# A change to a kernel

A Trainium2 kernel in raw Bass. Each change is traced through the code before it is run; then its result is given, and at the end why.

## The inputs

From the reference program:

~~~python
D_MODEL = 2048
BATCH = 1
SEQ = 256
DEPTH = 1
CHUNK = 64
Q_BLOCK = 128
MLA_HEADS = 8
MLA_Q_LORA = 512
MLA_KV_LORA = 256
MLA_NOPE = 128
MLA_ROPE = 64
MLA_V = 128
ROPE_THETA = 10000.0
FOX_HEADS = 8
FOX_HEAD_DIM = 128
D_FF = 4 * D_MODEL
EPS = 1e-6
OFF_CQ = 0
OFF_CKV = OFF_CQ + MLA_Q_LORA
OFF_KR = OFF_CKV + MLA_KV_LORA
OFF_FQ = OFF_KR + MLA_ROPE
OFF_FK = OFF_FQ + FOX_HEADS * FOX_HEAD_DIM
OFF_FV = OFF_FK + FOX_HEADS * FOX_HEAD_DIM
OFF_FF = OFF_FV + FOX_HEADS * FOX_HEAD_DIM
OFF_G = OFF_FF + FOX_HEADS
D_IN = OFF_G + 2 * D_MODEL
kernel_name = "hybrid_mla_fox_gated_block"
_drawn_inputs = setup_inputs
def setup_inputs(seed: int = 0) -> dict:
    key = jax.random.key(seed)
    ks = jax.random.split(key, 20)
    f32 = jnp.float32
    def w(k, shape, fan_in):
        return jax.random.normal(k, shape, f32) * (fan_in ** -0.5)
    def gain(k, shape):
        return 1.0 + 0.02 * jax.random.normal(k, shape, f32)
    return {
        "x": jax.random.normal(ks[0], (BATCH, SEQ, D_MODEL), f32),
        "attn_norm": gain(ks[1], (DEPTH, D_MODEL)),
        "w_in": w(ks[2], (DEPTH, D_MODEL, D_IN), D_MODEL),
        "fox_f_bias": jax.random.uniform(ks[3], (DEPTH, FOX_HEADS), f32, 1.0, 6.0),
        "q_norm": gain(ks[4], (DEPTH, MLA_Q_LORA)),
        "w_uq": w(ks[5], (DEPTH, MLA_Q_LORA, MLA_HEADS * (MLA_NOPE + MLA_ROPE)), MLA_Q_LORA),
        "kv_norm": gain(ks[6], (DEPTH, MLA_KV_LORA)),
        "w_ukv": w(ks[7], (DEPTH, MLA_KV_LORA, MLA_HEADS * (MLA_NOPE + MLA_V)), MLA_KV_LORA),
        "w_mla_branch": w(ks[8], (DEPTH, MLA_HEADS * MLA_V, D_MODEL), MLA_HEADS * MLA_V),
        "w_fox_branch": w(ks[9], (DEPTH, FOX_HEADS * FOX_HEAD_DIM, D_MODEL), FOX_HEADS * FOX_HEAD_DIM),
        "w_out": w(ks[10], (DEPTH, D_MODEL, D_MODEL), D_MODEL),
        "mlp_norm": gain(ks[11], (DEPTH, D_MODEL)),
        "w_up": w(ks[12], (DEPTH, D_MODEL, D_FF), D_MODEL),
        "w_down": w(ks[13], (DEPTH, D_FF, D_MODEL), D_FF),
        "final_norm": gain(ks[14], (D_MODEL,)),
    }
def setup_inputs(seed=0):
    import zlib
    import numpy as np
    out = dict(_drawn_inputs(seed))
    spreads = {}
    factors = {'attn_norm': 8.0, 'q_norm': 8.0, 'kv_norm': 8.0, 'mlp_norm': 9.471, 'final_norm': 7.739}
    for name, (base, spread) in spreads.items():
        noise = np.random.default_rng([zlib.crc32(name.encode()), seed]).standard_normal(out[name].shape)
        drawn = base * np.exp(spread * noise) if base else spread * noise
        out[name] = __import__('jax').numpy.asarray(drawn.astype(out[name].dtype))
    for name, factor in factors.items():
        out[name] = (out[name] * factor).astype(out[name].dtype)
    return out
~~~

## The kernel

This version passes the check below. Parts that the changes do not touch are left out, as marked.

~~~python
import math
from contextlib import ExitStack
import numpy as np
import concourse.bass as bass
from concourse import mybir
F32 = mybir.dt.float32
F32R = mybir.dt.float32r
ALU = mybir.AluOpType
ACT = mybir.ActivationFunctionType
AX = mybir.AxisListType
P = 128
D = 2048
T = 256
TB = T // P
CHUNK = 64
HEADS = 8
DH = 128
ROPE = 64
# ... lines 19 to 22 left out
KT = D // P
# ... lines 24 to 31 left out
SLABS, COLS = 4, 256
# ... lines 33 to 36 left out
FOX_SCALE = 1.0 / math.sqrt(DH)
MLA_SCALE = 1.0 / math.sqrt(DH + ROPE)
MASKED = -3.0e38
FF = ROPE
class Stage:
    def __init__(self, name, groups, units):
        self.name, self.groups, self.units = name, groups, units
        self.g0 = self.u0 = 0
# ... lines 45 to 61 left out
    for part in range(MLP_PARTS):
# ... lines 63 to 66 left out
        s.g0, s.u0 = g, u
# ... lines 68 to 70 left out
STAGES, N_GROUPS, N_UNITS = make_stages()
S = {s.name: s for s in STAGES}
assert N_UNITS % RING == 0
def make_due():
    due = [[] for _ in range(N_UNITS)]
    for s in STAGES:
        lead = RING if s.units > 1 else RING - 1
        for g in range(s.groups):
            last = s.u0 + (g // 2 if s.units == 0.5 else (g + 1) * s.units - 1)
            due[min(last + lead, N_UNITS - 1)].append((s, g))
    return due
DUE = make_due()
C_IDENT = 0
C_MASK_FOX = C_IDENT + P
# ... lines 85 to 92 stand in the diff
C_EPS = C_RIGHT_N + HEADS
C_COUNT = C_EPS + 1
G_ATTN = 0
G_Q = G_ATTN + KT
# ... lines 97 to 100 left out
G_COUNT = G_FBIAS + 1
def constants():
# ... lines 103 to 110 left out
    half = ROPE // 2
    inv = np.float32(1.0) / np.power(np.float32(ROPE_THETA),
                                     np.arange(0, ROPE, 2, dtype=np.float32) / np.float32(ROPE))
# ... lines 114 to 120 stand in the diff
        c[copy(n), C_LEFT + (0 if n >= 2 else 1)] = 1.0
        if n < 2:
            c[copy(n), C_RIGHT_M:C_RIGHT_M + HEADS] = -np.eye(HEADS)
# ... lines 124 to 127 left out
def program(nc, stream, x_t, consts, gains, out_t):
    sbuf0 = (nc.sbuf_base + 511) // 512 * 512
    kib = 1024
    def at(name, offset, *shape, dt=F32):
        return nc.alloc_sbuf_tensor_at(name, [P, *shape], dt, offset=sbuf0 + offset)
    raw = at("raw", 0, RING, SLABS, COLS)
    hl = at("hl", 16 * kib, RING, SLABS, 2, COLS, dt=F32R)
    H = 48 * kib
    o_fox = at("o_fox", H, HEADS, 2, T, dt=F32R)
    resid = at("resid", H, KT, T)
    o = H + 16 * kib
    cst = at("cst", o, C_COUNT)
    gain = at("gain", o + 8 * kib, G_COUNT)
# ... lines 141 to 150 stand in the diff
    x_hl = at("x_hl", A, KT, 2, T, dt=F32R)
    qn = at("qn", A, HEADS, T)
    kn = at("kn", A + 8 * kib, HEADS, T)
    v_mla = at("v_mla", A + 16 * kib, TB, HEADS * DH)
    qr = at("qr", A + 24 * kib, HEADS // 2, T)
    m_hl = at("m_hl", A, KT, 2, T, dt=F32R)
    B = A + 32 * kib
    fq = at("fq", B, HEADS, T)
    fk = at("fk", B + 8 * kib, HEADS, T)
    v_fox = at("v_fox", B + 16 * kib, TB, HEADS * DH)
    cq_hl = at("cq_hl", B + 24 * kib, KQ, 2, T, dt=F32R)
    o_mla = at("o_mla", B, HEADS, 2, T, dt=F32R)
# ... lines 163 to 169 stand in the diff
    gate = at("gate", C, 2 * KT, T)
    cq_z = at("cq_z", C, KQ, T)
# ... lines 172 to 178 left out
    ff_a = at("ff_a", C + 20 * kib, T)
    ff_b = at("ff_b", C + 21 * kib, T)
    ff_c = at("ff_c", C + 22 * kib, T)
    ff_hi = at("ff_hi", C + 23 * kib, T, dt=F32R)
    final_gain = at("final_gain", C, KT, T)
    final = at("final", C + 16 * kib, KT, T)
    hn_hl = at("hn_hl", C, KT, 2, T, dt=F32R)
    E = C + 32 * kib
    ckv_hl = at("ckv_hl", E, KKV, 2, T, dt=F32R)
    k_rope = at("k_rope", E + 4 * kib, 2, T)
# ... lines 189 to 195 stand in the diff
    ctx = ExitStack()
    with ctx:
        sem = lambda name: ctx.enter_context(nc.semaphore(name))
        bank = ctx.enter_context(nc.psum_tensor("bank", [P, 8, 512], F32))
# ... lines 200 to 202 left out
        halves_used = sem("halves_used")
        group_low = sem("group_low")
        group_out = sem("group_out")
        consts_in = sem("consts_in")
        gains_in = sem("gains_in")
# ... lines 208 to 214 stand in the diff
        tree = sem("tree")
# ... lines 216 to 229 stand in the diff
        bias_ready = sem("bias_ready")
        scored = sem("scored")
# ... lines 232 to 238 left out
        o_split = sem("o_split")
        gate_done = sem("gate_done")
        full_ready = sem("full_ready")
        full_hi = sem("full_hi")
        full_split = sem("full_split")
        relu_ready = sem("relu_ready")
        resid_done = sem("resid_done")
        resid_squared = sem("resid_squared")
        resid_summed = sem("resid_summed")
# ... lines 248 to 256 left out
        FULL0 = {"y_mla": 0}
        for i in range(MLP_PARTS):
            FULL0[f"up{i}"] = S["y_mla"].groups + i * FF_GROUPS
        X_NORM, Q_NORM, KV_NORM, MLP_NORM, LAST_NORM = range(5)
        NORMED0 = {Q_NORM: 0, KV_NORM: KQ // 2}
# ... lines 262 to 267 stand in the diff
                    body(g, g)
                return
            if (last - first) % 2:
                body(first, first)
                first += 1
# ... lines 273 to 275 left out
            elif last > first:
                with eng.Fori(0, (last - first) // 2) as i:
                    body(i * 2 + first, first)
                    body(i * 2 + (first + 1), first + 1)
        def slots_of(stage, g, j):
            if stage.units == 0.5:
                return [(stage.u0 + g // 2, (stage.u0 + j // 2) % RING)]
            n = stage.units
# ... lines 284 to 290 stand in the diff
                    if stage.units == 0.5 and j % 2:
                        return
# ... lines 293 to 296 left out
                first = LOOP_FROM.get(stage.name, 0)
# ... lines 298 to 301 left out
                if stage.name in ("cq", "fq", "y_fox"):
                    first = stage.groups
                last = stage.groups - (2 if stage is STAGES[-1] else 0)
                for g in range(min(first, stage.groups)):
                    turn(g, g)
                if first < last:
                    run(eng, stage, first, last, turn)
                    first = last
# ... lines 310 to 316 stand in the diff
        @block.sync
        def _(sp):
            for n in range(RING):
                sp.dma_start(x_in[:, 4 * n:4 * n + 4], x_t[:, 4 * n:4 * n + 4]).then_inc(x_loaded[n], 16)
                sp.dma_start(raw[:, n], stream[n]).then_inc(unit_loaded[n], 16)
            with sp.Fori(1, N_UNITS // RING) as turn:
                for k in range(RING):
                    sp.wait_ge(unit_split, turn * RING + (k + 1 - RING))
                    sp.dma_start(raw[:, k], stream[bass.ds(turn * RING + k, 1)].rearrange("a p s c -> p (a s) c"))\
                      .then_inc(unit_loaded[k], 16)
            for i in range(KT // 2):
                sp.wait_ge(final_done, i + 1)
                sp.dma_start(out_t[:, 2 * i:2 * i + 2], final[:, 2 * i:2 * i + 2]).then_inc(stored, 16)
# ... lines 330 to 342 stand in the diff
            nc.gpsimd.memset(right[:].bitcast(F32), 0.0).then_inc(zeroed, 1)
            for g in range(2):
                pool.wait_ge(qr_swapped, g + 1)
                table = lambda c: cst[:, c:c + T].unsqueeze(1).broadcast_to([P, 2, T])
                nc.gpsimd.tensor_tensor(qr_swap[:, g], qr_swap[:, g], table(C_SIN), ALU.mult).then_inc(pool_step, 1)
                nc.gpsimd.tensor_tensor(qr_z[:, g], qr_z[:, g], table(C_COS), ALU.mult).then_inc(pool_step, 1)
# ... lines 349 to 371 stand in the diff
                    pe.wait_ge(unit_split, n + 1)
                    slabs = range(SLABS)
                    if stage.units == 0.5:
                        slabs = range(2 * (j % 2), 2 * (j % 2) + 2)
                    if ready is not None:
                        ready(ui)
                    for s in slabs:
                        for sub in range(2 if narrow else 1):
                            x = moving(k)
                            first, end = k == 0, k == k_tiles - 1
                            for b in range(1 if narrow else 2):
                                ps = bank[:, b0 + b]
                                at_ = P * (sub if narrow else b)
                                if values:
# ... lines 386 to 388 left out
                                    last = nc.tensor.matmul(ps[:, T:], x[:, 1, tok], hl[:, slot, s, 0],
                                                            start=False, stop=end)
                                else:
                                    nc.tensor.matmul(ps, hl[:, slot, s, 0, at_:at_ + P],
                                                     x.rearrange("p h t -> p (h t)"), start=first, stop=False)
                                    last = nc.tensor.matmul(ps[:, T:], hl[:, slot, s, 1, at_:at_ + P], x[:, 0],
                                                            start=False, stop=end)
                            k += 1
                        if s % 2:
                            last.then_inc(halves_used, 1)
                assert k == k_tiles
            def x_ready(ui):
                pe.wait_ge(x_split, ui + 1)
            def x_ready_then_sum(ui):
# ... lines 403 to 412 stand in the diff
                    group(stage, g, j, lambda k: tile[:, k], k_tiles, **kw)
                run(pe, stage, first, last, body)
            def scores(i, branch):
                done = i + 4 * (branch == "mla")
                if done:
                    pe.wait_ge(max_ready, done)
# ... lines 419 to 422 left out
                for hh in range(2):
                    h = 2 * i + hh
                    for qs, ks, c0 in ((slice(0, P), slice(0, P), 0), (slice(P, T), slice(0, T), P)):
                        dst = bank[:, 4 + hh, c0:c0 + ks.stop]
# ... lines 427 to 467 left out
            plain(S["cq"], x_hl, KT, last=1, ready=x_ready)
            plain(S["cq"], x_hl, KT, first=1, ready=x_ready_then_sum)
            plain(S["ckv"], x_hl, KT)
# ... lines 471 to 483 stand in the diff
            attend(S["gates"], x_hl, KT, "fox")
            plain(S["gates"], x_hl, KT, first=8)
            pe.wait_ge(norm_split, KQ + KKV)
            plain(S["uq_nope"], cq_hl, KQ)
            plain(S["uq_rope"], cq_hl, KQ)
            plain(S["ukv_k"], ckv_hl, KKV)
            plain(S["ukv_v"], ckv_hl, KKV, values=True)
            pe.wait_ge(group_out, S["ukv_k"].g0 + S["ukv_k"].groups)
            pe.wait_ge(o_split, HEADS // 2)
            attend(S["y_fox"], o_fox, HEADS, "mla")
            def mla_ready(ui):
                pe.wait_ge(o_split, HEADS // 2 + 2 * (ui + 1))
            plain(S["y_mla"], o_mla, HEADS, ready=mla_ready)
            def merged_ready(ui):
                pe.wait_ge(full_split, 2 * (ui + 1))
            plain(S["w_out"], m_hl, KT, ready=merged_ready)
            for i in range(MLP_PARTS):
# ... lines 501 to 513 stand in the diff
                act.wait_ge(unit_loaded[slot], (n - slot) * (16 // RING) + 16)
                if not isinstance(n, int) or n >= RING:
                    units_free(n)
                nc.scalar.activation(hl[:, slot, :, 0], raw[:, slot], ACT.Copy).then_inc(unit_hi, 1)
            def units_free(n):
                act.wait_ge(halves_used, n * 2 - 2 * (RING - 1))
            def low_half(stage, g, j):
                b0 = pair_of(stage, j)
                act.wait_ge(halves_used, halves_until(stage, g))
                if stage.g0 + j >= 2:
                    act.wait_ge(group_out, g + (stage.g0 - 1))
                scale = {"fq": FOX_SCALE, "uq_nope": MLA_SCALE, "uq_rope": MLA_SCALE}.get(stage.name, 1.0)
                n = 1 if stage.name == "krff" else 2
                nc.scalar.activation(part[:, (stage.g0 + j) % 2, 0:n], bank[:, b0:b0 + n, T:], ACT.Copy,
# ... lines 528 to 534 stand in the diff
                nc.scalar.activation(sq[:], resid[:, bass.ds(2 * g, 2)], ACT.Square).then_inc(resid_squared, 1)
            def resid_gain(g, dst, gcol, done):
                for b in range(2):
                    nc.scalar.activation(dst(bass.ds(2 * g + b, 1)), resid[:, bass.ds(2 * g + b, 1)], ACT.Copy,
                                         scale=gain[:, bass.ds(2 * g + (gcol + b), 1)]).then_inc(done, 1)
            def norm_his(norm, kt, src, dst, gcol):
                for k in range(kt):
                    if k % 2 == 0:
                        act.wait_ge(normed, NORMED0[norm] + k // 2 + 1)
                    nc.scalar.activation(dst[:, k, 0], src[:, k], ACT.Copy,
                                         scale=gain[:, gcol + k:gcol + k + 1]).then_inc(norm_hi, 1)
# ... lines 546 to 560 left out
            def out_hi(i):
                dst = o_fox if i < 4 else o_mla
                act.wait_ge(mixed, i + 1)
                h = 2 * (i % 4)
                nc.scalar.activation(dst[:, h:h + 2, 0], bank[:, 6].rearrange("p (h t) -> p h t", h=2),
                                     ACT.Copy).then_inc(o_hi, 1)
            def attention_step(step, pair0):
                if step == -1:
                    exps(pair0)
                elif step % 2 == 0:
                    prob_t_copy(pair0 + step // 2)
                    if step < 6:
# ... lines 573 to 593 stand in the diff
                if name == "cq" and g == 0:
                    act.wait_ge(consts_in, 16)
                    root(X_NORM, 4, D)
                low_half(stage, g, j)
                if name == "ckv":
                    act.wait_ge(scaled, S["krff"].g0)
                    nc.scalar.activation(cq_sq[:], cq_z[:], ACT.Square).then_inc(squares_ready, 1)
                    nc.scalar.activation(ckv_sq[:], ckv_z[:], ACT.Square).then_inc(squares_ready, 1)
                elif name == "fq" and g == 0:
                    root(Q_NORM, 4, Q_LORA)
# ... lines 604 to 616 stand in the diff
                    attention_step(g, 0)
                elif name == "gates":
                    act.wait_ge(scaled, g + stage.g0)
# ... lines 620 to 622 left out
                elif name == "uq_nope" and g == 0:
                    act.wait_ge(scaled, S["gates"].g0 + S["gates"].groups)
                    sigmoids(S["gates"].groups - 1)
                elif name == "ukv_v" and g == stage.groups - 1:
                    attention_step(-1, 4)
# ... lines 628 to 643 stand in the diff
        @block.vector
        def _(dve):
            steps = [0]
            def then_wait(ins):
                steps[0] += 1
                ins.then_inc(vec_step, 1)
                dve.wait_ge(vec_step, steps[0])
            def unit_to_lo(n, slot):
                dve.wait_ge(unit_hi, n + 1)
                nc.vector.tensor_tensor(hl[:, slot, :, 1], raw[:, slot], hl[:, slot, :, 0].bitcast(F32),
                                        ALU.subtract).then_inc(unit_split, 1)
            def high_half(stage, g, j):
# ... lines 656 to 668 stand in the diff
                final_dst = dst
                if name in FROM_X:
                    dst = total
                if name in ("fq", "uq_nope", "uq_rope"):
                    scale = FOX_SCALE if name == "fq" else MLA_SCALE
                    ins = nc.vector.scalar_tensor_tensor(dst, high, scale, low, ALU.mult, ALU.add)
                else:
                    ins = nc.vector.tensor_tensor(dst, high, low, ALU.add)
                ins.then_inc(group_out, 1)
                if name not in FROM_X:
                    return
                summed(stage, g)
# ... lines 681 to 687 stand in the diff
                    ins = nc.vector.tensor_tensor(final_dst, total, rstd_both(X_NORM), ALU.mult)
                ins.then_inc(scaled, 1)
                dve.wait_ge(scaled, g + (stage.g0 + 1))
            def rstd_both(norm):
# ... lines 692 to 703 stand in the diff
                dve.wait_ge(normed, NORMED0[norm] + kt // 2)
                for k in range(kt):
                    dve.wait_ge(norm_hi, SPLIT0[norm] + k + 1)
                    nc.vector.scalar_tensor_tensor(dst[:, k, 1], tmp[:, k], gain[:, gcol + k:gcol + k + 1],
                                                   dst[:, k, 0].bitcast(F32), ALU.mult,
                                                   ALU.subtract).then_inc(norm_split, 1)
            def sum_resid_squares(stage, g, i):
                n = g + (RESID0[stage.name] - (i * S["down0"].groups) + 1)
                dve.wait_ge(resid_squared, n)
                nc.vector.tensor_tensor(sq_sum[:, i], sq_sum[:, i], sq[:], ALU.add).then_inc(resid_summed, 1)
                dve.wait_ge(resid_summed, n)
# ... lines 715 to 718 left out
            def rotate_keys():
                r = slice(0, ROPE)
                then_wait(swap_halves(kr_swap, kr_z, ROPE))
                then_wait(nc.vector.tensor_tensor(kr_swap[r], kr_swap[r], cst[r, C_SIN:C_SIN + T], ALU.mult))
                then_wait(nc.vector.tensor_tensor(kr_z[r], kr_z[r], cst[r, C_COS:C_COS + T], ALU.mult))
                then_wait(nc.vector.tensor_tensor(k_rope[r, 0], kr_z[r], kr_swap[r], ALU.add))
                nc.vector.tensor_copy(k_rope[ROPE:, 1], k_rope[r, 0]).then_inc(rope_ready, 1)
            def forget_logits():
                f = slice(FF, P)
                then_wait(nc.vector.tensor_scalar(ff_a[f], kr_z[f], gain[f, G_FBIAS:G_FBIAS + 1], None, ALU.add))
                then_wait(nc.vector.scalar_tensor_tensor(ff_b[f], ff_a[f], -1.0, ff_a[f], ALU.mult, ALU.max))
                nc.vector.tensor_scalar(ff_a[f], ff_a[f], 0.0, None, ALU.min).then_inc(ff_abs, 1)
                dve.wait_ge(ff_abs, 1)
            def forget_sums():
# ... lines 733 to 739 stand in the diff
                nc.vector.tensor_tensor(ff_b[f], ff_c[f], hi, ALU.subtract)
                then_wait(nc.vector.tensor_scalar(ff_a[f], hi, cst[f, C_PART:C_PART + 1], None, ALU.mult))
                then_wait(nc.vector.scalar_tensor_tensor(ff_c[f], ff_b[f], cst[f, C_PART + 1:C_PART + 2], ff_a[f],
                                                         ALU.mult, ALU.add))
                then_wait(nc.vector.tensor_scalar(left[f], ff_c[f], cst[f, C_LEFT:C_LEFT + 1],
                                                  cst[f, C_LEFT + 1:C_LEFT + 2], ALU.mult, ALU.add))
            def bias_factor(i):
# ... lines 747 to 749 left out
                for hh in range(2):
                    h = 2 * i + hh
                    ins = nc.vector.tensor_scalar(right[f, hh], ff_c[f], cst[f, C_RIGHT_M + h:C_RIGHT_M + h + 1],
# ... lines 753 to 775 left out
            def out_lo(i):
                dst = o_fox if i < 4 else o_mla
                dve.wait_ge(o_hi, i + 1)
                h = 2 * (i % 4)
                nc.vector.tensor_tensor(dst[:, h:h + 2, 1], bank[:, 6].rearrange("p (h t) -> p h t", h=2),
                                        dst[:, h:h + 2, 0].bitcast(F32), ALU.subtract).then_inc(o_split, 1)
            def attention_step(step, pair0):
# ... lines 783 to 785 left out
                elif step % 2 == 0:
                    if step < 6:
                        maxima(pair0 + step // 2 + 1)
# ... lines 789 to 815 stand in the diff
                nc.vector.tensor_tensor(resid[:, two], resid[:, two], zsum[:], ALU.add).then_inc(resid_done, 1)
                dve.wait_ge(resid_done, g + (RESID0[stage.name] + 1))
                if stage.name == "w_out":
                    for b in range(2):
                        one = bass.ds(2 * g + b, 1)
                        dve.wait_ge(resid_hi, g * 2 + (b + 1))
                        ins = nc.vector.scalar_tensor_tensor(
                            hn_hl[:, one, 1], resid[:, one], gain[:, bass.ds(2 * g + (G_MLP + b), 1)],
                            hn_hl[:, one, 0].bitcast(F32), ALU.mult, ALU.subtract)
                    ins.then_inc(resid_split, 1)
# ... lines 826 to 844 stand in the diff
                    nc.vector.tensor_tensor(x_sq[:, k - 1], x_sq[:, k - 1], x_sq[:, k], ALU.add).then_inc(tree, 1)
                    if k == 3:
                        dve.wait_ge(tree, 2)
                        nc.vector.tensor_tensor(x_sq[:, 0], x_sq[:, 0], x_sq[:, 2],
                                                ALU.add).then_inc(squares_ready, 1)
            def take(stage, g, j):
# ... lines 851 to 873 stand in the diff
                    attention_step(-1, 0)
                elif name == "gates" and j < 8:
                    attention_step(g, 0)
                elif name == "uq_rope":
                    swap_queries(g)
# ... lines 879 to 899 stand in the diff
    at = [0]
    def columns(w, k_first=0, k_count=None):
        k_count = w.shape[0] // P if k_count is None else k_count
        w = w[k_first * P:(k_first + k_count) * P]
        groups = w.shape[1] // COLS
# ... lines 905 to 919 left out
    for first in (OFF_FQ, OFF_FK, OFF_FV):
# ... lines 921 to 959 left out
~~~

## The check

Each version is built for the chip and then run in the instruction-level simulator with its race detector on. The run must end, and the outputs must be finite and agree with the reference within bounds. A version can fail by a data race, a semaphore race, a deadlock, NaN or inf, wrong values, a read of memory that it has not written, or a refusal by the build. The simulator fills memory that was never written with NaN and refuses most reads of bytes that still belong to an earlier tile.

## Change 1, to the kernel above

~~~diff
--- before.py
+++ after.py
@@ -85,8 +85,8 @@
 C_MASK_MLA = C_MASK_FOX + 3 * P
 C_COS = C_MASK_MLA + 3 * P
 C_SIN = C_COS + T
-C_ONES = C_SIN + T
-C_PART = C_ONES + T
+C_ONE = C_SIN + T
+C_PART = C_ONE + 1
 C_LEFT = C_PART + 2
 C_RIGHT_M = C_LEFT + 2
 C_RIGHT_N = C_RIGHT_M + HEADS
@@ -114,7 +114,7 @@
     angle = (inv[p % half][:, None] * np.arange(T, dtype=np.float32)[None, :]).astype(np.float32)
     c[:, C_COS:C_COS + T] = np.cos(angle)
     c[:, C_SIN:C_SIN + T] = np.where(p % ROPE < half, -1.0, 1.0)[:, None] * np.sin(angle)
-    c[:, C_ONES:C_ONES + T] = 1.0
+    c[:, C_ONE] = 1.0
     copy = lambda n: slice(FF + n * HEADS, FF + (n + 1) * HEADS)
     for n in range(4):
         c[copy(n), C_PART + n % 2] = 1.0
@@ -141,10 +141,10 @@
     cols = at("cols", o + 8 * kib + 512, 4, 4)
     part = at("part", o + 9 * kib, 2, 2, T)
     zsum = at("zsum", o + 13 * kib, 2, T)
-    std = at("std", o + 15 * kib, 2, T)
+    pair_sum = at("pair_sum", o + 13 * kib, 2, 2, T)
     prob = at("prob", o + 19 * kib, 2, 3, P)
     prob_t = at("prob_t", o + 22 * kib, 2, 3, P)
-    full = at("full", o + 19 * kib, 2, T)
+    full = at("full", o + 19 * kib, 2, 2, T)
     relu = at("relu", o + 17 * kib, 2, T)
     assert C_COUNT * 4 <= 8 * kib and G_COUNT * 4 <= 512
     A = o + 25 * kib
@@ -163,7 +163,6 @@
     qr_z = at("qr_z", B + 16 * kib, 2, 2, T)
     qr_swap = at("qr_swap", B + 20 * kib, 2, 2, T)
     x_sq = at("x_sq", B, 4, 4, T)
-    x_gain = at("x_gain", B + 16 * kib, KT, T)
     u_hl = at("u_hl", A, D_FF // P // MLP_PARTS, 2, T, dt=F32R)
     C = B + 32 * kib
     x_in = at("x_in", C, KT, T)
@@ -189,7 +188,8 @@
     left = at("left", E + 6 * kib, T, dt=F32R)
     right = at("right", E + 7 * kib, 2, T, dt=F32R)
     rstd = at("rstd", E + 9 * kib, 5, T)
-    rstd_col = at("rstd_col", E + 14 * kib, TB)
+    std_col = at("std_col", E + 14 * kib, 5, TB)
+    rstd_col = at("rstd_col", E + 14 * kib + 64, 5, TB)
     sq = at("sq", E + 15 * kib, 2, T)
     sq_sum = at("sq_sum", E + 17 * kib, 2, 2, T)
     assert sbuf0 + E + 21 * kib <= nc.sbuf_usable_end, (sbuf0 + E + 21 * kib, nc.sbuf_usable_end)
@@ -208,7 +208,6 @@
         x_loaded = [sem(f"x_loaded{i}") for i in range(4)]
         resid_in = sem("resid_in")
         zeroed = sem("zeroed")
-        x_gained = sem("x_gained")
         x_hi = sem("x_hi")
         x_split = sem("x_split")
         x_squared = sem("x_squared")
@@ -216,14 +215,15 @@
         squares_ready = sem("squares_ready")
         squares_summed = sem("squares_summed")
         std_done = sem("std_done")
+        rstd_col_done = sem("rstd_col_done")
+        rstd_spread = sem("rstd_spread")
         rstd_ready = sem("rstd_ready")
-        rstd_turned = sem("rstd_turned")
         scaled = sem("scaled")
         normed = sem("normed")
         norm_hi = sem("norm_hi")
         norm_split = sem("norm_split")
         rope_ready = sem("rope_ready")
-        weighted = sem("weighted")
+        pair_used = sem("pair_used")
         ff_exp = sem("ff_exp")
         ff_ln = sem("ff_ln")
         ff_abs = sem("ff_abs")
@@ -262,6 +262,7 @@
         SPLIT0 = {Q_NORM: 0, KV_NORM: KQ}
         RESID0 = {"w_out": 0, "down0": S["w_out"].groups, "down1": 2 * S["w_out"].groups}
         FROM_X = ("cq", "ckv", "krff", "fq", "fk", "fv", "gates")
+        SHORT0, SHORT_GROUPS = S["uq_nope"].g0, S["y_fox"].g0 - S["uq_nope"].g0
         def run(eng, stage, first, last, body):
             if 2 * stage.units % RING:
                 for g in range(first, last):
@@ -284,7 +285,7 @@
             return [(g * n + (stage.u0 + k), (stage.u0 + j * n + k) % RING) for k in range(n)]
         def unit_index(stage, g, k):
             return stage.u0 + g // 2 if stage.units == 0.5 else stage.u0 + g * stage.units + k
-        LOOP_FROM = {"fk": 2, "gates": 10, "up0": 2}
+        LOOP_FROM = {"fk": 2, "gates": 10, "y_mla": 3, "up0": 2}
         def walk(eng, split, take):
             for stage in STAGES:
                 def turn(g, j, stage=stage):
@@ -310,7 +311,18 @@
                 for g in range(first, stage.groups):
                     turn(g, g)
         def pair_of(stage, j):
+            n = stage.g0 + j - SHORT0
+            if 0 <= n < SHORT_GROUPS:
+                return 2 * (n % 4)
             return 2 * ((stage.g0 + j) % 2)
+        def wait_for_banks(pe, stage, g, j):
+            n = stage.g0 + j - SHORT0
+            if 2 <= n < 4:
+                pe.wait_ge(o_split, HEADS // 2)
+            elif 4 <= n < SHORT_GROUPS:
+                pe.wait_ge(group_out, g + (stage.g0 - 3))
+            elif stage.g0 + j >= 2:
+                pe.wait_ge(group_out, g + (stage.g0 - 1))
         def halves_until(stage, g):
             halves = int(2 * stage.units)
             return g * halves + (int(2 * stage.u0) + halves)
@@ -330,13 +342,8 @@
             sp.wait_ge(stored, 16 * (KT // 2))
         @block.gpsimd
         def _(pool):
+            pool.wait_ge(x_loaded[2], 16)
             pool.dma_start(cst[:], consts).then_inc(consts_in, 16)
-            pool.wait_ge(gains_in, 16)
-            for i in range(4):
-                q = slice(4 * i, 4 * i + 4)
-                pool.wait_ge(x_loaded[i], 16)
-                g4 = gain[:, G_ATTN + 4 * i:G_ATTN + 4 * i + 4].unsqueeze(2).broadcast_to([P, 4, T])
-                nc.gpsimd.tensor_tensor(x_gain[:, q], x_in[:, q], g4, ALU.mult).then_inc(x_gained, 1)
             nc.gpsimd.memset(sq_sum[:], 0.0).then_inc(zeroed, 1)
             nc.gpsimd.memset(k_rope[:], 0.0).then_inc(zeroed, 1)
             nc.gpsimd.memset(left[:].bitcast(F32), 0.0).then_inc(zeroed, 1)
@@ -349,23 +356,48 @@
                 pool.wait_ge(pool_step, 2 * (g + 1))
                 nc.gpsimd.tensor_tensor(qr[:, 2 * g:2 * g + 2], qr_z[:, g], qr_swap[:, g],
                                         ALU.add).then_inc(rope_ready, 1)
+            pool.wait_ge(gate_done, S["gates"].groups)
+            for g in range(S["y_fox"].groups):
+                gs = slice(KT + 2 * g, KT + 2 * g + 2)
+                pool.wait_ge(group_out, S["y_fox"].g0 + g + 1)
+                nc.gpsimd.tensor_tensor(gate[:, gs], gate[:, gs], pair_sum[:, g % 2], ALU.mult).then_inc(pair_used, 1)
             pool.wait_ge(halves_used, halves_until(S["y_fox"], S["y_fox"].groups - 1))
             pool.dma_start(resid[:], x_t).then_inc(resid_in, 16)
+            done = S["y_fox"].groups
+            pool.wait_ge(pair_used, done)
+            for g in range(S["y_mla"].groups):
+                pool.wait_ge(group_out, S["y_mla"].g0 + g + 1)
+                gs = slice(2 * g, 2 * g + 2)
+                nc.gpsimd.tensor_tensor(gate[:, gs], gate[:, gs], pair_sum[:, g % 2], ALU.mult).then_inc(pair_used, 1)
+                pool.wait_ge(pair_used, done + g + 1)
+                if g >= 2:
+                    pool.wait_ge(full_split, g - 1)
+                nc.gpsimd.tensor_tensor(full[:, g % 2], gate[:, gs], gate[:, KT + 2 * g:KT + 2 * g + 2],
+                                        ALU.add).then_inc(full_ready, 1)
         @block.tensor
         def _(pe):
             def norm_sum(norm, b, tiles):
-                if norm in (MLP_NORM, LAST_NORM):
-                    pe.wait_ge(resid_summed, (norm - MLP_NORM + 1) * S["w_out"].groups)
-                else:
+                if norm == MLP_NORM:
+                    pe.wait_ge(resid_summed, S["w_out"].groups)
+                elif norm != LAST_NORM:
                     pe.wait_ge(squares_ready, norm + 1)
-                for i, tile in enumerate(tiles):
-                    last = nc.tensor.matmul(bank[:, b, 0:T], cst[:, C_ONES:C_ONES + P], tile,
-                                            start=i == 0, stop=i == len(tiles) - 1)
+                for tb in range(TB):
+                    for i, tile in enumerate(tiles):
+                        if norm == LAST_NORM and tb == 0 and i in (0, 2):
+                            pe.wait_ge(resid_summed, 2 * S["w_out"].groups - 1 + i // 2)
+                        last = nc.tensor.matmul(bank[:, b, T + tb:T + tb + 1], tile[:, tb * P:tb * P + P],
+                                                cst[:, C_ONE:C_ONE + 1], start=i == 0, stop=i == len(tiles) - 1)
                 last.then_inc(squares_summed, 1)
+            def spread(norm, b):
+                pe.wait_ge(rstd_col_done, norm + 1)
+                for tb in range(TB):
+                    last = nc.tensor.matmul(bank[:, b, tb * P:tb * P + P],
+                                            rstd_col[:, norm, tb:tb + 1].broadcast_to([P, P]),
+                                            cst[:, C_IDENT:C_IDENT + P], start=True, stop=True)
+                last.then_inc(rstd_spread, 1)
             def group(stage, g, j, moving, k_tiles, values=False, narrow=False, ready=None):
                 b0 = pair_of(stage, j)
-                if stage.g0 + j >= 2:
-                    pe.wait_ge(group_out, g + (stage.g0 - 1))
+                wait_for_banks(pe, stage, g, j)
                 k = 0
                 units = slots_of(stage, g, j)
                 for ui, (n, slot) in enumerate(units):
@@ -403,10 +435,19 @@
                 if ui == 2:
                     pe.wait_ge(consts_in, 16)
                     norm_sum(X_NORM, 4, [x_sq[:, 0, k] for k in range(4)])
+                elif ui == 3:
+                    spread(X_NORM, 4)
+            def spread_q_kv(ui):
+                if ui == 3:
+                    spread(Q_NORM, 4)
+                    spread(KV_NORM, 5)
             def resid_ready(ui):
                 pe.wait_ge(resid_split, 2 * (ui + 1))
                 if ui == 3:
                     norm_sum(MLP_NORM, 4, [sq_sum[:, 0, k] for k in range(2)])
+            def spread_mlp(ui):
+                if ui == 3:
+                    spread(MLP_NORM, 4)
             def plain(stage, tile, k_tiles, first=0, last=None, **kw):
                 last = stage.groups if last is None else last
                 def body(g, j):
@@ -471,13 +512,10 @@
             plain(S["krff"], x_hl, KT, narrow=True)
             plain(S["fq"], x_hl, KT, last=1)
             pe.wait_ge(rstd_ready, X_NORM + 1)
-            for tb in range(TB):
-                last = nc.tensor.transpose(bank[:, 7, tb * P:tb * P + P], rstd[:, X_NORM, tb * P:tb * P + P],
-                                           cst[:, C_IDENT:C_IDENT + P])
-            last.then_inc(rstd_turned, 1)
             norm_sum(Q_NORM, 4, [cq_sq[:, k] for k in range(KQ)])
             norm_sum(KV_NORM, 5, [ckv_sq[:, k] for k in range(KKV)])
-            plain(S["fq"], x_hl, KT, first=1)
+            plain(S["fq"], x_hl, KT, first=1, last=2, ready=spread_q_kv)
+            plain(S["fq"], x_hl, KT, first=2)
             plain(S["fk"], x_hl, KT)
             plain(S["fv"], x_hl, KT, values=True)
             pe.wait_ge(scaled, S["fk"].g0 + S["fk"].groups)
@@ -501,13 +539,15 @@
                 up = S[f"up{i}"]
                 if i == 0:
                     plain(up, hn_hl, KT, last=1, ready=resid_ready)
-                    plain(up, hn_hl, KT, first=1)
+                    plain(up, hn_hl, KT, first=1, last=2, ready=spread_mlp)
+                    plain(up, hn_hl, KT, first=2)
                 else:
                     plain(up, hn_hl, KT)
                 def hidden_ready(ui, base=FULL0[f"up{i}"]):
                     pe.wait_ge(full_split, base + 2 * (ui + 1))
                 plain(S[f"down{i}"], u_hl, D_FF // P // MLP_PARTS, ready=hidden_ready)
-            norm_sum(LAST_NORM, 4, [sq_sum[:, 1, k] for k in range(2)])
+            norm_sum(LAST_NORM, 4, [sq_sum[:, 1, k] for k in range(2)] + [sq[:, k] for k in range(2)])
+            spread(LAST_NORM, 5)
         @block.scalar
         def _(act):
             def unit_to_hi(n, slot):
@@ -528,7 +568,7 @@
                                      scale=scale).then_inc(group_low, 1)
             def root(norm, b, d):
                 act.wait_ge(squares_summed, norm + 1)
-                nc.scalar.activation(std[:, norm % 2], bank[:, b, 0:T], ACT.Sqrt, scale=1.0 / d,
+                nc.scalar.activation(std_col[:, norm], bank[:, b, T:T + TB], ACT.Sqrt, scale=1.0 / d,
                                      bias=cst[:, C_EPS:C_EPS + 1]).then_inc(std_done, 1)
             def square_resid(stage, g):
                 act.wait_ge(resid_done, g + (RESID0[stage.name] + 1))
@@ -573,21 +613,25 @@
                         exps(pair0 + step // 2 + 1)
                 else:
                     out_hi(pair0 + step // 2)
-            def value_hi(stage, g, dst):
+            def value_hi(stage, g, j, dst):
                 f = g + FULL0[stage.name]
                 if stage.name != "y_mla":
                     act.wait_ge(relu_ready, f + (1 - FULL0["up0"]))
-                    nc.scalar.activation(full[:], relu[:], ACT.Square).then_inc(full_ready, 1)
+                    nc.scalar.activation(full[:, j % 2], relu[:], ACT.Square).then_inc(full_ready, 1)
                 act.wait_ge(full_ready, f + 1)
-                nc.scalar.activation(dst[:, bass.ds(2 * g, 2), 0], full[:], ACT.Copy).then_inc(full_hi, 1)
+                nc.scalar.activation(dst[:, bass.ds(2 * g, 2), 0], full[:, j % 2], ACT.Copy).then_inc(full_hi, 1)
             act.dma_start(gain[:], gains).then_inc(gains_in, 16)
+            act.wait_ge(gains_in, 16)
             def split(stage, g, j, k):
                 if stage.name == "cq" and g == 0:
-                    act.wait_ge(x_gained, k + 1)
-                    nc.scalar.activation(x_hl[:, 4 * k:4 * k + 4, 0], x_gain[:, 4 * k:4 * k + 4],
-                                         ACT.Copy).then_inc(x_hi, 1)
+                    act.wait_ge(x_loaded[k], 16)
+                    for i in range(4 * k, 4 * k + 4):
+                        nc.scalar.activation(x_hl[:, i, 0], x_in[:, i], ACT.Copy,
+                                             scale=gain[:, G_ATTN + i:G_ATTN + i + 1]).then_inc(x_hi, 1)
                 elif stage.name == "cq":
                     nc.scalar.activation(x_sq[:, k], x_in[:, 4 * k:4 * k + 4], ACT.Square).then_inc(x_squared, 1)
+                elif stage.name == "up0" and j == 1 and k == 2:
+                    root(MLP_NORM, 4, D)
                 unit_to_hi(*slots_of(stage, g, j)[k])
             def take(stage, g, j):
                 name = stage.name
@@ -604,13 +648,14 @@
                     root(KV_NORM, 5, KV_LORA)
                 elif name == "fq" and g == 1:
                     norm_his(Q_NORM, KQ, cq_n, cq_hl, G_Q)
+                elif name == "fq" and g == 2:
                     norm_his(KV_NORM, KKV, ckv_n, ckv_hl, G_KV)
-                elif name == "fq" and g == 3:
+                elif name == "fk" and g == 0:
                     act.wait_ge(ff_abs, 1)
                     nc.scalar.activation(ff_c[FF:], ff_b[FF:], ACT.Exp, scale=-1.0).then_inc(ff_exp, 1)
                     act.wait_ge(ff_exp, 1)
                     nc.scalar.activation(ff_b[FF:], ff_c[FF:], ACT.Ln,
-                                         bias=cst[FF:, C_ONES:C_ONES + 1]).then_inc(ff_ln, 1)
+                                         bias=cst[FF:, C_ONE:C_ONE + 1]).then_inc(ff_ln, 1)
                 elif name == "fv" and j == stage.groups - 1:
                     attention_step(-1, 0)
                 elif name == "gates" and j < 8:
@@ -628,16 +673,20 @@
                 elif name == "y_fox":
                     attention_step(g, 4)
                 elif name == "y_mla":
-                    value_hi(stage, g, m_hl)
+                    if j:
+                        value_hi(stage, g - 1, j - 1, m_hl)
+                    if j == stage.groups - 1:
+                        value_hi(stage, g, j, m_hl)
                 elif name == "w_out":
                     square_resid(stage, g)
                     resid_gain(g, lambda k: hn_hl[:, k, 0], G_MLP, resid_hi)
                 elif name.startswith("up"):
-                    if name == "up0" and j == 0:
-                        root(MLP_NORM, 4, D)
-                    value_hi(stage, g, u_hl)
+                    value_hi(stage, g, j, u_hl)
                 elif name == "down1":
-                    square_resid(stage, g)
+                    if j < stage.groups - 1:
+                        square_resid(stage, g)
+                    else:
+                        act.wait_ge(resid_done, RESID0[name] + g + 1)
                     resid_gain(g, lambda k: final_gain[:, k], G_FINAL, gain_done)
             walk(act, split, take)
             root(LAST_NORM, 4, D)
@@ -656,13 +705,16 @@
                 b0 = pair_of(stage, j)
                 dve.wait_ge(group_low, g + (stage.g0 + 1))
                 low, name = part[:, (stage.g0 + j) % 2], stage.name
+                merging = {"y_fox": 0, "y_mla": S["y_fox"].groups}.get(name)
+                if merging is not None and merging + j >= 2:
+                    dve.wait_ge(pair_used, g + (merging - 1))
                 two = bass.ds(2 * g, 2)
                 dst = {"cq": lambda: cq_z[:, two], "ckv": lambda: ckv_z[:, two],
                        "krff": lambda: kr_z[:], "fq": lambda: fq[:, two], "fk": lambda: fk[:, two],
                        "fv": lambda: v_fox[:, :, bass.ds(COLS * g, COLS)], "gates": lambda: gate[:, two],
                        "uq_nope": lambda: qn[:, two], "uq_rope": lambda: qr_z[:, g],
                        "ukv_k": lambda: kn[:, two],
-                       "ukv_v": lambda: v_mla[:, :, bass.ds(COLS * g, COLS)]}.get(name, lambda: zsum[:])()
+                       "ukv_v": lambda: v_mla[:, :, bass.ds(COLS * g, COLS)]}.get(name, lambda: zsum[:] if merging is None else pair_sum[:, j % 2])()
                 high, total = bank[:, b0:b0 + 2, 0:T], zsum[:]
                 if name == "krff":
                     high, low, total = bank[:, b0, 0:T], low[:, 0], zsum[:, 0]
@@ -681,7 +733,7 @@
                 if name == "fv":
                     for tb in range(TB):
                         ins = nc.vector.tensor_scalar(v_fox[:, tb, bass.ds(COLS * g, COLS)], zsum[:, tb],
-                                                      rstd_col[:, tb:tb + 1], None, ALU.mult)
+                                                      rstd_col[:, X_NORM, tb:tb + 1], None, ALU.mult)
                 elif name == "krff":
                     ins = nc.vector.tensor_tensor(final_dst, total, rstd[:, X_NORM], ALU.mult)
                 else:
@@ -692,12 +744,16 @@
                 return rstd[:, norm].unsqueeze(1).broadcast_to([P, 2, T])
             def reciprocal_rms(norm):
                 dve.wait_ge(std_done, norm + 1)
-                nc.vector.reciprocal(rstd[:, norm], std[:, norm % 2]).then_inc(rstd_ready, 1)
+                nc.vector.reciprocal(rstd_col[:, norm], std_col[:, norm]).then_inc(rstd_col_done, 1)
+            def take_rstd(norm):
+                dve.wait_ge(rstd_spread, norm + 1)
+                nc.vector.tensor_copy(rstd[:, norm], bank[:, 5 if norm == KV_NORM else 4, 0:T])\
+                  .then_inc(rstd_ready, 1)
                 dve.wait_ge(rstd_ready, norm + 1)
             def summed(stage, g):
                 dve.wait_ge(group_out, g + (stage.g0 + 1))
             def norm(norm, kt, src, tmp, dst, gcol):
-                reciprocal_rms(norm)
+                take_rstd(norm)
                 for j in range(kt // 2):
                     nc.vector.tensor_tensor(tmp[:, 2 * j:2 * j + 2], src[:, 2 * j:2 * j + 2], rstd_both(norm),
                                             ALU.mult).then_inc(normed, 1)
@@ -733,7 +789,7 @@
                 f = slice(FF, P)
                 dve.wait_ge(ff_ln, 1)
                 then_wait(nc.vector.tensor_tensor(ff_a[f], ff_a[f], ff_b[f], ALU.subtract))
-                then_wait(nc.vector.tensor_tensor_scan(ff_c[f], cst[f, C_ONES:C_ONES + T], ff_a[f], 0.0,
+                then_wait(nc.vector.tensor_tensor_scan(ff_c[f], cst[f, C_ONE:C_ONE + 1].broadcast_to([P - FF, T]), ff_a[f], 0.0,
                                                        ALU.mult, ALU.add))
                 then_wait(nc.vector.tensor_copy(ff_hi[f], ff_c[f]))
                 hi = ff_hi[f].bitcast(F32)
@@ -789,27 +845,15 @@
                         normalize(pair0 + step // 2 + 1)
                 else:
                     out_lo(pair0 + step // 2)
-            def value_lo(stage, g, dst):
+            def value_lo(stage, g, j, dst):
                 f = g + FULL0[stage.name]
                 dve.wait_ge(full_hi, f + 1)
-                nc.vector.tensor_tensor(dst[:, bass.ds(2 * g, 2), 1], full[:],
+                nc.vector.tensor_tensor(dst[:, bass.ds(2 * g, 2), 1], full[:, j % 2],
                                         dst[:, bass.ds(2 * g, 2), 0].bitcast(F32),
                                         ALU.subtract).then_inc(full_split, 1)
             def swap_queries(g):
                 summed(S["uq_rope"], g)
                 swap_halves(qr_swap[:, g], qr_z[:, g], P).then_inc(qr_swapped, 1)
-            def fox_gated(g):
-                summed(S["y_fox"], g)
-                gs = slice(KT + 2 * g, KT + 2 * g + 2)
-                then_wait(nc.vector.tensor_tensor(gate[:, gs], gate[:, gs], zsum[:], ALU.mult))
-            def merge(g):
-                summed(S["y_mla"], g)
-                nc.vector.tensor_tensor(zsum[:], zsum[:], gate[:, bass.ds(2 * g, 2)], ALU.mult).then_inc(weighted, 1)
-                dve.wait_ge(weighted, g + 1)
-                nc.vector.tensor_tensor(full[:], zsum[:], gate[:, bass.ds(2 * g + KT, 2)],
-                                        ALU.add).then_inc(full_ready, 1)
-                dve.wait_ge(full_ready, g + 1)
-                value_lo(S["y_mla"], g, m_hl)
             def add_resid(stage, g):
                 summed(stage, g)
                 two = bass.ds(2 * g, 2)
@@ -826,19 +870,33 @@
                     sum_resid_squares(stage, g, 0)
                 elif stage.name == "down1":
                     sum_resid_squares(stage, g, 1)
-            def hidden(stage, g):
+            def last_resid(stage, g):
+                b0 = pair_of(stage, g)
+                two = slice(2 * g, 2 * g + 2)
+                dve.wait_ge(halves_used, halves_until(stage, g))
+                then_wait(nc.vector.tensor_tensor(zsum[:], bank[:, b0:b0 + 2, 0:T], resid[:, two], ALU.add))
+                dve.wait_ge(group_low, stage.g0 + g + 1)
+                nc.vector.tensor_tensor(resid[:, two], zsum[:], part[:, (stage.g0 + g) % 2],
+                                        ALU.add).then_inc(resid_done, 1)
+                dve.wait_ge(resid_done, RESID0[stage.name] + g + 1)
+                nc.vector.tensor_tensor(sq[:], resid[:, two], resid[:, two], ALU.mult).then_inc(resid_summed, 1)
+            def hidden(stage, g, j):
                 summed(stage, g)
                 f = g + FULL0[stage.name]
                 nc.vector.scalar_tensor_tensor(relu[:], zsum[:], 0.0, rstd_both(MLP_NORM), ALU.max,
                                                ALU.mult).then_inc(relu_ready, 1)
                 dve.wait_ge(relu_ready, f + (1 - FULL0["up0"]))
-                value_lo(stage, g, u_hl)
+                value_lo(stage, g, j, u_hl)
             def split(stage, g, j, k):
                 if stage.name == "cq" and g == 0:
-                    q = slice(4 * k, 4 * k + 4)
-                    dve.wait_ge(x_hi, k + 1)
-                    nc.vector.tensor_tensor(x_hl[:, q, 1], x_gain[:, q], x_hl[:, q, 0].bitcast(F32),
-                                            ALU.subtract).then_inc(x_split, 1)
+                    for i in range(4 * k, 4 * k + 4):
+                        dve.wait_ge(x_hi, i + 1)
+                        ins = nc.vector.scalar_tensor_tensor(
+                            x_hl[:, i, 1], x_in[:, i], gain[:, G_ATTN + i:G_ATTN + i + 1],
+                            x_hl[:, i, 0].bitcast(F32), ALU.mult, ALU.subtract)
+                    ins.then_inc(x_split, 1)
+                elif stage.name == "up0" and j == 1 and k == 2:
+                    reciprocal_rms(MLP_NORM)
                 unit_to_lo(*slots_of(stage, g, j)[k])
                 if stage.name == "cq" and g == 1 and k in (1, 3):
                     dve.wait_ge(x_squared, k + 1)
@@ -851,23 +909,27 @@
                 name = stage.name
                 if name == "cq" and g == 0:
                     reciprocal_rms(X_NORM)
-                elif name == "y_fox" and g == 0:
-                    dve.wait_ge(gate_done, S["gates"].groups)
+                    take_rstd(X_NORM)
                 elif name == "w_out" and j == 0:
                     dve.wait_ge(resid_in, 16)
+                if stage is STAGES[-1] and j == stage.groups - 1:
+                    last_resid(stage, g)
+                    return
                 high_half(stage, g, j)
                 if name == "krff":
                     dve.wait_ge(consts_in, 16)
                     dve.wait_ge(zeroed, 4)
                     rotate_keys()
+                elif name == "fq" and g == 0:
+                    reciprocal_rms(Q_NORM)
+                    reciprocal_rms(KV_NORM)
                 elif name == "fq" and g == 1:
                     norm(Q_NORM, KQ, cq_z, cq_n, cq_hl, G_Q)
+                elif name == "fq" and g == 2:
                     norm(KV_NORM, KKV, ckv_z, ckv_n, ckv_hl, G_KV)
-                elif name == "fq" and g == 2:
+                elif name == "fq" and g == 3:
                     forget_logits()
-                elif name == "fk" and j == 0:
-                    dve.wait_ge(rstd_turned, 1)
-                    then_wait(nc.vector.tensor_copy(rstd_col[:], bank[:, 7, 0:T:P]))
+                elif name == "fk" and g == 1:
                     forget_sums()
                     bias_factor(0)
                 elif name == "fv" and j == stage.groups - 1:
@@ -879,21 +941,25 @@
                 elif name == "ukv_v" and g == stage.groups - 1:
                     attention_step(-1, 4)
                 elif name == "y_fox":
-                    fox_gated(g)
                     attention_step(g, 4)
                 elif name == "y_mla":
-                    merge(g)
+                    if j:
+                        value_lo(stage, g - 1, j - 1, m_hl)
+                    if j == stage.groups - 1:
+                        value_lo(stage, g, j, m_hl)
                 elif name in RESID0:
                     add_resid(stage, g)
                 elif name.startswith("up"):
                     if name == "up0" and j == 0:
-                        reciprocal_rms(MLP_NORM)
-                    hidden(stage, g)
+                        take_rstd(MLP_NORM)
+                    hidden(stage, g, j)
             walk(dve, split, take)
             reciprocal_rms(LAST_NORM)
+            dve.wait_ge(rstd_spread, LAST_NORM + 1)
             for k in range(0, KT, 2):
                 dve.wait_ge(gain_done, k + 2)
-                nc.vector.tensor_tensor(final[:, k:k + 2], final_gain[:, k:k + 2], rstd_both(LAST_NORM),
+                nc.vector.tensor_tensor(final[:, k:k + 2], final_gain[:, k:k + 2],
+                                        bank[:, 5, 0:T].unsqueeze(1).broadcast_to([P, 2, T]),
                                         ALU.mult).then_inc(final_done, 1)
 def pack_stream(w_in, w_uq, w_ukv, w_mla_branch, w_fox_branch, w_out, w_up, w_down):
     stream = np.empty((N_UNITS, P, SLABS, COLS), w_in.dtype)
~~~

### Trace

1. The hunks, in order.
- Constants: the ones table becomes the single column `C_ONE`.
- SBUF: `pair_sum` (4 KiB at o+13), `full` grown to 4 KiB (o+19), `std_col` and `rstd_col`; `std` and `x_gain` go.
- Semaphores: `rstd_col_done`, `rstd_spread`, `pair_used` added; `x_gained`, `rstd_turned`, `weighted` removed.
- `LOOP_FROM["y_mla"] = 3`.
- `pair_of` and `wait_for_banks`: the short stages rotate over all 8 PSUM banks.
- Pool: x gain removed, y_fox/y_mla gating added.
- PE: column norm sums and `spread` in banks 4 and 5.
- ACT: x high halves with scale, `root` on columns, `value_hi` delayed by a group in y_mla.
- DVE: `take_rstd`, `last_resid`, delayed `value_lo`, final product read from bank 5.

2. SBUF overlaps. `pair_sum` covers o+13 to o+17 KiB; `relu` starts at o+17. `full` covers o+19 to o+23, over `prob` (19 to 22) and the first KiB of `prob_t` (22 to 25). Does Pool write `full` while attention still uses those? Pool waits on `group_out` of y_mla, whose matmuls followed `mla_ready`; for y_mla group 0 that is `o_split` up to 4+4 = 8, after the last attention output. Closed there.

3. Pool gating. `pair_sum[:, g % 2]` is rewritten by DVE behind `dve.wait_ge(pair_used, g + (merging - 1))`: y_fox g=2 waits for 1, g=7 for 6, y_mla g=0 for 7. Each covers the read two groups earlier. `zsum` shares bytes with `pair_sum[0]`, and w_out's `zsum` write has no `pair_used` wait. Its matmuls need `full_split` 8, hence `full_ready` 8, which follows all Pool reads. The rewrite of `full[g % 2]` waits `full_split` g-1, so group g-2 is finished.

4. Does `if j == stage.groups - 1` ever hold for y_mla, given the loop's static j? Takes run late through `DUE`: two units per group and a lead of 4 put group 7's take at w_out's fourth unit. The lines that peel that turn are left out. No fault shows. The fk g=1 take falls in turn 2 of 4, through the left-out branch of `run`; not decided here.

5. Norm sums. `norm_sum` writes columns T and T+1 with M=128, N=1, one complete accumulation group after the other. `start` in the second clears written bits but not data, so column T survives. `root` reads both, DVE takes the reciprocal into `rstd_col`, PE waits `rstd_col_done` and multiplies the broadcast column by the identity: element (p, t) becomes rstd(t). Legal, and `take_rstd` waits `rstd_spread`. For LAST_NORM the waits are 2*8-1 = 15 and 16: seven down1 groups plus eight w_out groups give 15, and `last_resid` gives 16.

6. Entry to the new banks. cq 2, ckv 1, krff 1, fq/fk/fv 4 each, gates 16 give `SHORT0` = 32. Groups n=0,1 use banks 0 and 2 with waits 31 and 32. n=2,3 use 4-5 and 6-7 behind `o_split` 4, the end of the fox attention. n=4 waits `group_out` 33, so group 32 is drained. Entry and rotation are right.

7. Exit from the new banks. uq_nope 4, uq_rope 2, ukv_k 4 put ukv_v group 0 at n=10 (absolute 42, banks 4-5) and group 1 at n=11 (banks 6-7). The last ukv_v group waits `group_out` 3+42-3 = 42; the explicit wait before `attend(S["y_fox"], ...)` is ukv_k's 38+4 = 42. That proves groups through 41 only. `scores` writes `bank[:, 4 + hh, ...]`. What then orders its first mla write after ACT and DVE have read banks 4-5 for group 42? In the old version those groups sat in banks 0 to 3. If `scores` is the first thing in `attend`, the printed waits do not protect it. `max_ready` 4 concerns fox, and two stretches (419 to 422, and the body of `attend`) are left out. If a y_fox group came first, its wait for 45 would cover it. Strong suspicion of a PSUM overwrite, not fully closed by printed lines.

8. `last_resid`, the final down1 group. `dve.wait_ge(halves_used, halves_until(stage, g))`, then DVE reads `bank[:, b0:b0 + 2, 0:T]`. ACT still runs `low_half` for this group: it waits on the same `halves_used` count and reads `bank[:, b0:b0 + n, T:]`. Both engines start from the same PE increment.

9. Does anything separate those reads? `high_half` had `dve.wait_ge(group_low, g + (stage.g0 + 1))` before its bank read. Here `group_low` is waited for only after the first `tensor_tensor`. `then_wait` orders DVE with itself. ACT waits for nothing from DVE's first add: `low_half` asks for `halves_used` and `group_out` of the group two back. Bank b0 holds 512 fp32, so 0:T and T: lie in one 2 KiB bank on all four quadrants. The Trainium skill's PSUM page states that ScalarE and VectorE touching one bank × quadrant together collide, reads against reads and disjoint columns included. This is an unordered bank conflict on the printed lines, on every run where the two overlap.

10. Remaining places. The second add in `last_resid` waits `group_low` before reading `part`. `sq` is rewritten by DVE after its own earlier reads, and ACT skips `square_resid` there, so no writer clashes. The final product reads bank 5 behind `rstd_spread` 5. x: ACT waits `x_loaded[k]` and `gains_in`; DVE waits `x_hi` i+1, which follows both.

11. Ranking. Met first would be step 7, scores over undrained ukv_v banks, probable but dependent on unseen lines. Certain from printed lines is step 9, ACT and DVE in one bank with no order. Both are the same class. The doubt left is whether the checker counts two reads as a conflict and whether hidden lines guard the scores. The forecast is a PSUM data race.

Verdict before the run: it fails with a data race (chance of passing: 24 in 100).

### Result

The version failed with a data race.

~~~text
PsumBankConflict: PSUM bank conflict (core 0): PE WRITE(bank) and the earlier Activation READ(bank) both use PSUM bank 4, partitions 0-31, and nothing orders them: the earlier instruction is Activation instruction #255 and engine PE is only synchronized with Activation instructions through #253.
Prior Instruction I-4728 : ACT Activation wait:S[group_out]>=41 out=[dt.float32@part_56_set:[[1024, 128], [1, 512]]] in=[dt.float32@bank_set+2304:[[4096, 128], [512, 2], [1, 256]], 0, 1, 0] func=ActivationFunctionType.Copy  update:S[group_low]++1
Current Instruction I-2167 :  PE Matmult wait:S[rope_ready]>=2 out=[dt.float32@bank_set+2048:[[4096, 128], [1, 128]]] in=[dt.float32@kn_65_set:[[2048, 128], [1, 128]], dt.float32@qn_64_set:[[2048, 128], [1, 128]]] start_tensor_calc=True stop_tensor_calc=False tile_size=(128, 128) tile_position=(0, 0) 
~~~

## Trying a fix

Step 7 found it: Activation's `group_out>=41` marks group 42, whose bank 4 read is #255; PE's `rope_ready>=2` matmul is ordered only through #253. A repair must drain groups 42 and 43 before `attend`, and separate the bank readers of step 9.

~~~diff
--- before.py
+++ after.py
@@ -527,5 +527,5 @@
             plain(S["ukv_k"], ckv_hl, KKV)
             plain(S["ukv_v"], ckv_hl, KKV, values=True)
-            pe.wait_ge(group_out, S["ukv_k"].g0 + S["ukv_k"].groups)
+            pe.wait_ge(group_out, S["ukv_v"].g0 + 2)
             pe.wait_ge(o_split, HEADS // 2)
             attend(S["y_fox"], o_fox, HEADS, "mla")
@@ -875,6 +875,6 @@
                 two = slice(2 * g, 2 * g + 2)
                 dve.wait_ge(halves_used, halves_until(stage, g))
+                dve.wait_ge(group_low, stage.g0 + g + 1)
                 then_wait(nc.vector.tensor_tensor(zsum[:], bank[:, b0:b0 + 2, 0:T], resid[:, two], ALU.add))
-                dve.wait_ge(group_low, stage.g0 + g + 1)
                 nc.vector.tensor_tensor(resid[:, two], zsum[:], part[:, (stage.g0 + g) % 2],
                                         ALU.add).then_inc(resid_done, 1)
~~~

A count of 44 covers groups 42 and 43, so banks 4 to 7 are read out by both engines before the mla scores. Their takes need no weight unit that PE has not yet freed, so a deadlock is unlikely. In `last_resid` the `group_low` wait now orders the two readers, and Activation does not need that add first. The remaining risk is a fault in y_fox, y_mla or the last norm that the first message hid, partly behind left-out lines. Chance of passing: 80 in 100.

The patched version passed the check.

The run confirms that the reported bank conflict is gone, and the check found nothing else in the patched version, which was not run on a chip. The waits cure the fault. The printed `scores` writes banks 4 and 5, for which a count of 43 is enough; group 43 sits in banks 6-7. Whether `attend` uses those banks before a y_fox group's own wait covers group 43 rests on left-out lines, so the need for a count of 44 is not shown. Given up are some overlap there and the overlap of the first add in `last_resid` with `low_half`. No run tested that second hunk alone.

## Why change 1 failed

The deciding rule is that accesses by different engines to one PSUM bank and quadrant must be ordered. It comes from the message and the Trainium skill's PSUM page.

In the passing kernel the parity rule put the first `ukv_v` group in banks 0-1, so the same wait before `attend` was enough.

A chip would be harmed whenever the two overlap (not run): that page gives a hardware error and wrong data.

The trace in hindsight. Step 7 decided it, with the right groups, banks and wait. It left open whether `scores` comes first in `attend`, whose body is left out; the message settles that the mla score matmul does reach bank 4 unordered.

Steps 8 and 9 named a second place: ACT and DVE reading one bank unordered in the last `down1` group. The message does not speak of it. The patched version orders the two reads, and no run had the first hunk without the second, so whether the checker objects to that read pair is not known.

Step 4 rested on left-out peeling lines.

To carry over. When a change moves groups to other PSUM banks, recount every later wait that guards the next user of those banks: a count that was enough for the old banks may stop one group short.
